# Expert router logits: the projection weight tile padded from 36 to 40 columns, with the matmul and add that use it

A Trainium2 kernel in Tile, reviewed for correctness before it was run.

## The reference

~~~python
import math
import jax, jax.numpy as jnp
from jax import lax
import numpy as np
D_MODEL = 1024
BATCH = 1
SEQ = 512
DEPTH = 1
CHUNK = 64
D_CONV = 1024
CONV_WIDTH = 3
HEAD_DIM = 64
N_HEADS = 16
D_ATT = N_HEADS * HEAD_DIM
Q_BLOCK = 128
N_GROUPS = 4
EXPERTS_PER_GROUP = 8
N_EXPERTS = N_GROUPS * EXPERTS_PER_GROUP
TOP_K = 2
D_EXPERT = 512
MOE_BLOCK = 256
EPS = 1e-6
SPLITS = (D_CONV, D_CONV, D_CONV, D_ATT, D_ATT, D_ATT, N_HEADS, D_MODEL, D_MODEL)
D_IN_PROJ = sum(SPLITS)
kernel_name = "hybrid_conv_fox_hiermoe_block"
def rmsnorm(x, g):
    xf = x.astype(jnp.float32)
    y = xf * lax.rsqrt(jnp.mean(xf * xf, axis=-1, keepdims=True) + EPS)
    return (y * g.astype(jnp.float32)).astype(x.dtype)
def split_cols(p):
    idx = np.cumsum(np.array(SPLITS))[:-1].tolist()
    return jnp.split(p, idx, axis=-1)
def short_conv(b, c, u, conv_w, conv_b):
    S = u.shape[1]
    z = c * u
    zp = jnp.pad(z, ((0, 0), (CONV_WIDTH - 1, 0), (0, 0)))
    acc = conv_b
    for i in range(CONV_WIDTH):
        acc = acc + conv_w[i] * zp[:, i:i + S]
    return b * acc
def forgetting_attention(q, k, v, f_logit, b_forget):
    B, S, H, dh = q.shape
    log_f = jax.nn.log_sigmoid(f_logit.astype(jnp.float32) + b_forget.astype(jnp.float32))
    cum = jnp.transpose(jnp.cumsum(log_f, axis=1), (0, 2, 1))
    scale = 1.0 / math.sqrt(dh)
    outs = []
    for qb in range(S // Q_BLOCK):
        qs, qe = qb * Q_BLOCK, (qb + 1) * Q_BLOCK
        qblk = q[:, qs:qe]
        kp, vp = k[:, :qe], v[:, :qe]
        s = jnp.einsum('bqhd,bkhd->bhqk', qblk, kp).astype(jnp.float32) * scale
        s = s + (cum[:, :, qs:qe, None] - cum[:, :, None, :qe])
        t_pos = jnp.arange(qs, qe)[:, None]
        s_pos = jnp.arange(qe)[None, :]
        s = jnp.where(s_pos <= t_pos, s, -jnp.inf)
        p = jax.nn.softmax(s, axis=-1).astype(v.dtype)
        outs.append(jnp.einsum('bhqk,bkhd->bqhd', p, vp))
    return jnp.concatenate(outs, axis=1)
def token_mixer(h, w_in, conv_w, conv_b, b_forget, w_conv_out, w_att_out, w_out):
    B, S, _ = h.shape
    proj = h @ w_in
    cb, cc, cu, q, k, v, f_logit, g_conv, g_att = split_cols(proj)
    y_conv = short_conv(cb, cc, cu, conv_w, conv_b) @ w_conv_out
    o = forgetting_attention(q.reshape(B, S, N_HEADS, HEAD_DIM),
                             k.reshape(B, S, N_HEADS, HEAD_DIM),
                             v.reshape(B, S, N_HEADS, HEAD_DIM),
                             f_logit, b_forget)
    y_att = o.reshape(B, S, D_ATT) @ w_att_out
    m = jax.nn.sigmoid(g_conv) * y_conv + jax.nn.sigmoid(g_att) * y_att
    return m @ w_out
def hier_moe(h, w_router_group, w_router_expert, w_e_gate, w_e_up, w_e_down):
    B, S, D = h.shape
    T = B * S
    hf = h.reshape(T, D)
    pg = jax.nn.softmax((hf @ w_router_group).astype(jnp.float32), axis=-1)
    g_val, g_idx = lax.top_k(pg, 1)
    le = jnp.einsum('td,gde->tge', hf, w_router_expert).astype(jnp.float32)
    le_sel = jnp.take_along_axis(le, g_idx[:, :, None], axis=1)[:, 0]
    pe = jax.nn.softmax(le_sel, axis=-1)
    e_val, e_idx = lax.top_k(pe, TOP_K)
    e_val = e_val / jnp.sum(e_val, axis=-1, keepdims=True)
    w_tok = (g_val * e_val).astype(h.dtype)
    expert = (g_idx * EXPERTS_PER_GROUP + e_idx).astype(jnp.int32)
    A = T * TOP_K
    flat_e = expert.reshape(A)
    flat_w = w_tok.reshape(A)
    flat_tok = jnp.arange(A, dtype=jnp.int32) // TOP_K
    order = jnp.argsort(flat_e)
    sorted_e = flat_e[order]
    counts = jnp.bincount(flat_e, length=N_EXPERTS)
    padded = (counts + MOE_BLOCK - 1) // MOE_BLOCK * MOE_BLOCK
    start_sorted = jnp.cumsum(counts) - counts
    end_padded = jnp.cumsum(padded)
    start_padded = end_padded - padded
    rank = jnp.arange(A, dtype=jnp.int32) - start_sorted[sorted_e]
    dest = start_padded[sorted_e] + rank
    n_rows = A + N_EXPERTS * MOE_BLOCK
    n_blocks = n_rows // MOE_BLOCK
    row_tok = jnp.zeros((n_rows,), jnp.int32).at[dest].set(flat_tok[order])
    row_w = jnp.zeros((n_rows,), h.dtype).at[dest].set(flat_w[order])
    block_e = jnp.minimum(
        jnp.searchsorted(end_padded, jnp.arange(n_blocks) * MOE_BLOCK, side='right'),
        N_EXPERTS - 1).astype(jnp.int32)
    x_rows = hf[row_tok].reshape(n_blocks, MOE_BLOCK, D)
    def expert_block(args):
        xb, e = args
        a = xb @ w_e_gate[e]
        u = xb @ w_e_up[e]
        return (jax.nn.silu(a) * u) @ w_e_down[e]
    y_rows = lax.map(expert_block, (x_rows, block_e)).reshape(n_rows, D)
    y = jax.ops.segment_sum(y_rows * row_w[:, None], row_tok, num_segments=T)
    return y.reshape(B, S, D)
def setup_inputs(seed: int = 0) -> dict:
    key = jax.random.key(seed)
    ks = jax.random.split(key, 20)
    f32 = jnp.float32
    nrm = lambda k, shape, fan: jax.random.normal(k, shape, f32) * (fan ** -0.5)
    return {
        "x": jax.random.normal(ks[0], (BATCH, SEQ, D_MODEL), f32),
        "norm_mix_g": 1.0 + 0.02 * jax.random.normal(ks[1], (D_MODEL,), f32),
        "w_in": nrm(ks[2], (D_MODEL, D_IN_PROJ), D_MODEL),
        "conv_w": nrm(ks[3], (CONV_WIDTH, D_CONV), CONV_WIDTH),
        "conv_b": 0.01 * jax.random.normal(ks[4], (D_CONV,), f32),
        "b_forget": jax.random.uniform(ks[5], (N_HEADS,), f32, 1.0, 6.0),
        "w_conv_out": nrm(ks[6], (D_CONV, D_MODEL), D_CONV),
        "w_att_out": nrm(ks[7], (D_ATT, D_MODEL), D_ATT),
        "w_out": nrm(ks[8], (D_MODEL, D_MODEL), D_MODEL),
        "norm_ffn_g": 1.0 + 0.02 * jax.random.normal(ks[9], (D_MODEL,), f32),
        "w_router_group": nrm(ks[10], (D_MODEL, N_GROUPS), D_MODEL),
        "w_router_expert": nrm(ks[11], (N_GROUPS, D_MODEL, EXPERTS_PER_GROUP), D_MODEL),
        "w_e_gate": nrm(ks[12], (N_EXPERTS, D_MODEL, D_EXPERT), D_MODEL),
        "w_e_up": nrm(ks[13], (N_EXPERTS, D_MODEL, D_EXPERT), D_MODEL),
        "w_e_down": nrm(ks[14], (N_EXPERTS, D_EXPERT, D_MODEL), D_EXPERT),
        "norm_final_g": 1.0 + 0.02 * jax.random.normal(ks[15], (D_MODEL,), f32),
    }
def reference(x, norm_mix_g, w_in, conv_w, conv_b, b_forget, w_conv_out, w_att_out, w_out,
              norm_ffn_g, w_router_group, w_router_expert, w_e_gate, w_e_up, w_e_down,
              norm_final_g):
    for _ in range(DEPTH):
        x = x + token_mixer(rmsnorm(x, norm_mix_g), w_in, conv_w, conv_b, b_forget,
                            w_conv_out, w_att_out, w_out)
        x = x + hier_moe(rmsnorm(x, norm_ffn_g), w_router_group, w_router_expert,
                         w_e_gate, w_e_up, w_e_down)
    return rmsnorm(x, norm_final_g)
_drawn_inputs = setup_inputs
def setup_inputs(seed=0):
    import zlib
    import numpy as np
    out = dict(_drawn_inputs(seed))
    spreads = {}
    factors = {'conv_b': 4.929, 'norm_final_g': 2.864}
    for name, (base, spread) in spreads.items():
        noise = np.random.default_rng([zlib.crc32(name.encode()), seed]).standard_normal(out[name].shape)
        drawn = base * np.exp(spread * noise) if base else spread * noise
        out[name] = __import__('jax').numpy.asarray(drawn.astype(out[name].dtype))
    for name, factor in factors.items():
        out[name] = (out[name] * factor).astype(out[name].dtype)
    return out
~~~

## The kernel before

This version read memory that it had not written, or went out of bounds:

~~~text
RuntimeError: Attempt to read data for psum tensor plb0_5074 (id: 264) accessed memory that's potentially conflicting with
  - pt2_4970 (line 485, id: 257)
~~~

Parts that the change does not touch are left out, as marked.

~~~python
import math
from contextlib import ExitStack
from itertools import islice
import numpy as np
import concourse.bass as bass
import concourse.bacc as _bacc
import concourse.tile as _tile
from concourse import bass_utils, mybir
from concourse.masks import make_identity
from concourse._compat import with_exitstack
F32 = mybir.dt.float32
F32R = mybir.dt.float32r
BF = mybir.dt.bfloat16
I32 = mybir.dt.int32
U32 = mybir.dt.uint32
AF = mybir.ActivationFunctionType
ALU = mybir.AluOpType
AX = mybir.AxisListType
PSUM = bass.MemoryType.PSUM
DRAM = bass.MemoryType.DRAM
P = 128
T = 512
D = 1024
NK = D // P
NTB = T // P
NH = 16
DH = 64
EPS = 1e-6
CW = 256
NEG = -1e30
BIG = 1 << 16
NB_B = 6
NHALF, XHALF = 5, 1
GRP = 3
GROUPS = [3] * 9 + [2, 1, 1, 1]
ORDER = [p + 16 * j for p in range(16) for j in range(2)]
COL_B, COL_C, COL_U = 0, 1024, 2048
COL_Q, COL_K, COL_V = 3072, 4096, 5120
COL_F, COL_GC, COL_GA = 6144, 6160, 7184
@with_exitstack
def block_kernel(ctx, tc, x, norm_mix_g, w_in, conv_w, conv_b, b_forget, w_conv_out,
# ... lines 42 to 46 left out
    const = ctx.enter_context(tc.tile_pool(name="const", bufs=1))
    dram = ctx.enter_context(tc.tile_pool(name="dram", bufs=1, space=DRAM))
    identf = const.tile([P, P], F32, name="identf")
    make_identity(nc, identf)
    identb = const.tile([P, P], BF, name="identb")
    nc.vector.tensor_copy(identb, identf)
    maskb = const.tile([P, P], BF, name="maskb")
# ... lines 54 to 56 left out
    eps_t = const.tile([P, 1], F32, name="eps_t")
    nc.vector.memset(eps_t, EPS)
    wraw = ctx.enter_context(tc.tile_pool(name="wraw", bufs=2))
    whl = ctx.enter_context(tc.tile_pool(name="whl", bufs=NHALF))
    ph1 = ExitStack()
    hpool = ph1.enter_context(tc.tile_pool(name="hpool", bufs=1))
    psp = ph1.enter_context(tc.tile_pool(name="psp", bufs=2, space=PSUM))
# ... lines 64 to 66 left out
    HK = NK // 2
    def half(name, pool=whl):
        return (pool.tile([P, HK * CW], F32R, tag="whi", name=f"whi_{name}"),
                pool.tile([P, HK * CW], F32R, tag="wlo", name=f"wlo_{name}"))
    def load_w(src, name):
        n = src.shape[-1]
        raw = wraw.tile([P, NK, CW], F32, tag="wraw", name=f"raw_{name}")
        nc.sync.dma_start(raw[:, :, :n], src.rearrange("(k p) f -> p k f", p=P))
        res = ([], [])
        for i in range(2):
            hl = [t.rearrange("p (k f) -> p k f", k=HK) for t in half(f"{name}_{i}")]
            split(raw[:, i * HK:(i + 1) * HK, :n], hl[0][:, :, :n], hl[1][:, :, :n])
            for r, t in zip(res, hl):
                r.append(t)
        return res
    def blk(t, k, sl):
        return t[k // HK][:, k % HK, sl] if isinstance(t, list) else t[:, k, sl]
    def mm3(ps, lhs, rhs, lsl, rsl):
        i = 0
        for k in range(NK):
            for a, b in ((0, 0), (0, 1), (1, 0)):
                nc.tensor.matmul(ps, blk(lhs[a], k, lsl), blk(rhs[b], k, rsl),
                                 start=i == 0, stop=i == 3 * NK - 1)
                i += 1
    hT = (hpool.tile([P, NK, T], F32R, name="hT_hi"), hpool.tile([P, NK, T], F32R, name="hT_lo"))
    def rsqrt(dst, ss, pool):
        n = ss.shape[-1]
        v = pool.tile([P, n], F32, tag="rs_v", name="rs_v")
        nc.vector.tensor_scalar(v, ss, 1.0 / D, EPS, op0=ALU.mult, op1=ALU.add)
        vh = pool.tile([P, n], F32, tag="rs_h", name="rs_h")
        nc.vector.tensor_scalar_mul(vh, v, -0.5)
        y = pool.tile([P, n], F32, tag="rs_y", name="rs_y")
# ... lines 99 to 101 left out
        t = pool.tile([P, n], F32, tag="rs_t", name="rs_t")
# ... lines 103 to 105 left out
    NV = 4 * NK
    cols = const.tile([P, NV], F32, name="cols")
    pre = {}
    with tc.tile_pool(name="s0", bufs=2, side="right") as s0:
        gmix = s0.tile([P, D], F32, name="gmix", bufs=1)
        nc.scalar.dma_start(gmix, norm_mix_g.rearrange("(o d) -> o d", o=1).to_broadcast([P, D]))
        vrow = s0.tile([NV, P], F32, name="vrow", bufs=1)
        for i in range(3):
            nc.gpsimd.dma_start(vrow[i * NK:(i + 1) * NK], conv_w[i].rearrange("(k p) -> k p", p=P))
        nc.gpsimd.dma_start(vrow[3 * NK:4 * NK], conv_b.rearrange("(k p) -> k p", p=P))
        xs = []
        for tb in range(NTB):
            xt = s0.tile([P, D], F32, name=f"xt{tb}", bufs=1)
# ... lines 119 to 122 left out
        for tb in range(NTB):
            ss = s0.tile([P, 1], F32, tag="ss", name="ss")
            sq = s0.tile([P, D], F32, tag="sq", name="sq")
            nc.scalar.activation(sq, xs[tb], AF.Square, accum_out=ss)
            rstd = s0.tile([P, 1], F32, tag="rstd", name="rstd")
            rsqrt(rstd, ss, s0)
            xn = s0.tile([P, D], F32, tag="xn", name="xn")
            nc.vector.scalar_tensor_tensor(xn, xs[tb], rstd, gmix, op0=ALU.mult, op1=ALU.mult)
            for k4 in range(2):
                pt = psp.tile([P, 4, P], F32, tag="proj", name="pt")
                for k in range(4):
                    kk = 4 * k4 + k
                    nc.tensor.transpose(pt[:, k], xn[:, kk * P:(kk + 1) * P], identf)
                ks, ts_ = slice(4 * k4, 4 * k4 + 4), slice(tb * P, (tb + 1) * P)
                nc.scalar.activation(hT[0][:, ks, ts_], pt, AF.Copy)
                nc.vector.tensor_sub(hT[1][:, ks, ts_], pt, hT[0][:, ks, ts_].bitcast(F32))
        pv = psp.tile([P, T], F32, tag="proj", name="pv")
        nc.tensor.transpose(pv[:, :NV], vrow, identf[:NV, :NV])
        nc.vector.tensor_copy(cols, pv[:, :NV])
    ncd = dram.tile([NH, T], F32, name="ncd")
    with tc.tile_pool(name="fp", bufs=1) as fp:
        wf = load_w(w_in[:, COL_F:COL_F + NH], "f")
        bf_ = fp.tile([NH, 1], F32, name="bf_")
        nc.scalar.dma_start(bf_, b_forget.rearrange("(h o) -> h o", o=1))
        pf = psp.tile([P, T], F32, tag="proj", name="pf")
        mm3(pf[:NH], wf, hT, slice(0, NH), slice(0, T))
        z = fp.tile([NH, T], F32, name="z")
        nc.vector.tensor_scalar_add(z, pf[:NH], bf_)
        az = fp.tile([NH, T], F32, name="az")
        nc.scalar.activation(az, z, AF.Abs)
        e = fp.tile([NH, T], F32, name="e")
        nc.scalar.activation(e, az, AF.Exp, scale=-1.0)
        e2 = fp.tile([NH, T], F32, name="e2")
        nc.vector.tensor_scalar_add(e2, e, 2.0)
        nc.vector.reciprocal(e2, e2)
        s = fp.tile([NH, T], F32, name="s")
        nc.vector.tensor_mul(s, e, e2)
        s2 = fp.tile([NH, T], F32, name="s2")
        nc.vector.tensor_mul(s2, s, s)
        acc = fp.tile([NH, T], F32, name="acc")
# ... lines 163 to 167 left out
        nlf = fp.tile([NH, T], F32, name="nlf")
        nc.vector.scalar_tensor_tensor(nlf, z, 0.0, acc, op0=ALU.min, op1=ALU.subtract)
        cum = fp.tile([NH, T], F32, name="cum")
        zero = fp.tile([NH, T], F32, name="zero")
        nc.vector.memset(zero, 0.0)
        nc.vector.tensor_tensor_scan(cum, nlf, zero, 0.0, op0=ALU.add, op1=ALU.add)
        ncum = fp.tile([NH, T], F32, name="ncum")
        nc.vector.tensor_scalar_mul(ncum, cum, -1.0)
        nc.scalar.dma_start(ncd, ncum)
    opool = ph1.enter_context(tc.tile_pool(name="opool", bufs=1))
    NSG = 2
    sgp = opool.tile([P, NSG, T], F32, name="sgp")
    def gate_units():
        for fb in range(NSG):
            if fb % 2 == 0:
                w = load_w(w_in[:, COL_GA + fb * P:COL_GA + fb * P + CW], f"ga{fb}")
            ps = psp.tile([P, T], F32, tag="proj", name=f"pga{fb}")
# ... lines 185 to 187 left out
    oT = (opool.tile([P, NK, T], F32R, tag="ohi", name="oT_hi"),
          opool.tile([P, NK, T], F32R, tag="olo", name="oT_lo"))
    PT_OFF = (0, 512, 896, 1152)
    PT_Q0 = (0, 128, 256, 256)
    P_OFF = (0, 128, 384, 768)
    with tc.tile_pool(name="att", bufs=2, side="right") as att, \
            tc.tile_pool(name="ps_s", bufs=2, space=PSUM) as ps_s, \
            tc.tile_pool(name="ps_t", bufs=2, space=PSUM) as ps_t, \
            tc.tile_pool(name="ps_o", bufs=2, space=PSUM) as ps_o:
        zt = att.tile([P, P], F32, name="zt", bufs=1)
        nc.vector.memset(zt, 0.0)
        PTs = []
        for i in range(2):
            pr = (att.tile([P, 1408], F32R, name=f"PThi{i}", bufs=1),
                  att.tile([P, 1408], F32R, name=f"PTlo{i}", bufs=1))
# ... lines 203 to 207 left out
        def proj_v(g):
            w = pre["v"] if g == 0 else load_w(w_in[:, COL_V + g * CW:COL_V + (g + 1) * CW], f"v{g}")
            for j in range(2):
                vv[2 * g + j] = [att.tile([P, NTB, P], F32R, tag=f"v{a}", name=f"v{a}{2 * g + j}", bufs=3)
                                 for a in ("hi", "lo")]
            for t2 in range(2):
                ps = psp.tile([P, 2, CW], F32, tag="proj", name=f"psv{g}_{t2}")
# ... lines 215 to 223 left out
        def proj_qk(g):
            for nm, c0 in (("q", COL_Q), ("k", COL_K)):
                w = load_w(w_in[:, c0 + g * CW:c0 + (g + 1) * CW], f"{nm}{g}")
                for j in range(2):
                    pair = 2 * g + j
                    ps = psp.tile([P, T], F32, tag="proj", name=f"ps{nm}{pair}")
                    mm3(ps, w, hT, slice(j * P, (j + 1) * P), slice(0, T))
                    hi = att.tile([P, T], F32R, tag=f"{nm}hi", name=f"{nm}hi{pair}", bufs=4)
                    lo = att.tile([P, T], F32R, tag=f"{nm}lo", name=f"{nm}lo{pair}", bufs=4)
# ... lines 233 to 242 left out
        def scores(h):
# ... lines 244 to 246 left out
            nct = att.tile([P, T], F32, tag="nct", name=f"nct{h}")
            nc.scalar.dma_start(nct, ncd[h:h + 1].to_broadcast([P, T]))
            Pt = att.tile([P, 1280], F32, tag="P", name=f"P{h}")
            mx = att.tile([P, NTB], F32, tag="mx", name=f"mx{h}")
            sm = att.tile([P, NTB], F32, tag="sm", name=f"sm{h}")
            for qb in range(NTB):
                kw = (qb + 1) * P
                n = max(kw, 256)
                ps = ps_s.tile([P, T], F32, tag="s", name=f"s{h}_{qb}")
                qs = slice(qb * P, (qb + 1) * P)
                for i, (a, b) in enumerate(((0, 0), (0, 1), (1, 0))):
                    nc.tensor.matmul(ps[:, :n], q[a][rows, qs], k[b][rows, :n], start=i == 0, stop=False)
                nc.tensor.matmul(ps[:, qs], identb, maskb, start=False, stop=True)
                nc.vector.tensor_tensor_reduce(Pt[:, P_OFF[qb]:P_OFF[qb] + kw], ps[:, :kw], nct[:, :kw],
                                               1.0, NEG, ALU.add, ALU.max, mx[:, qb:qb + 1])
# ... lines 262 to 273 left out
        def transp(h):
            Pt = st.pop(h)
            PT = PTs[h % 2]
            for kb in range(NTB):
                ps = ps_t.tile([P, T], F32, tag="t", name=f"t{h}_{kb}")
                n = (NTB - kb) * P
                for qb in range(kb, NTB):
                    nc.tensor.transpose(ps[:, (qb - kb) * P:(qb - kb + 1) * P],
                                        Pt[:, P_OFF[qb] + kb * P:P_OFF[qb] + (kb + 1) * P], identf)
                o = PT_OFF[kb] + (P if kb == 3 else 0)
                nc.scalar.activation(PT[0][:, o:o + n], ps[:, :n], AF.Copy)
                nc.vector.tensor_sub(PT[1][:, o:o + n], ps[:, :n], PT[0][:, o:o + n].bitcast(F32))
        def pvmm(h):
            pair, r = h // 2, (h % 2) * DH
            v = vv[pair]
            PT = PTs[h % 2]
            po = ps_o.tile([P, T], F32, tag="o", name=f"o{h}")
            for kb in range(NTB):
                q0 = PT_Q0[kb]
                n = T - q0
                for i, (a, b) in enumerate(((0, 0), (0, 1), (1, 0))):
                    nc.tensor.matmul(po[:, q0:], v[a][:, kb],
                                     PT[b][:, PT_OFF[kb]:PT_OFF[kb] + n],
                                     start=kb == 0 and i == 0, stop=kb == NTB - 1 and i == 2)
            rows = slice(r, r + DH)
            nc.scalar.activation(oT[0][rows, pair], po[rows], AF.Copy)
            nc.vector.tensor_sub(oT[1][rows, pair], po[rows], oT[0][rows, pair].bitcast(F32))
        def step(gen):
            try:
                next(gen)
            except StopIteration:
                pass
        for _ in gen_proj(0):
            pass
        scores(0)
        for g in range(4):
            gen = gen_proj(g + 1) if g < 3 else gate_units()
            for i in range(4):
                h = 4 * g + i
                step(gen)
                if i < 3:
                    scores(h + 1)
                else:
                    for _ in gen:
                        pass
                    if g < 3:
                        scores(h + 1)
                transp(h)
                if i < 3:
                    step(gen)
                pvmm(h)
    x2p = ctx.enter_context(tc.tile_pool(name="x2p", bufs=1, side="right"))
    rt = ctx.enter_context(tc.tile_pool(name="rt", bufs=1, side="right"))
    h2d = dram.tile([T, D], F32, name="h2d")
    gffn = rt.tile([P, D], F32, name="gffn")
    nc.sync.dma_start(gffn, norm_ffn_g.rearrange("(o d) -> o d", o=1).to_broadcast([P, D]))
    wr = rt.tile([P, NK, 36], F32, name="wr")
    gcol = rt.tile([P, NK], F32, name="gcol")
    nc.gpsimd.dma_start(gcol, norm_ffn_g.rearrange("(k p) -> p k", p=P))
    nc.gpsimd.dma_start(wr[:, :, 32:36], w_router_group.rearrange("(k p) g -> p k g", p=P))
    for g in range(4):
        nc.gpsimd.dma_start(wr[:, :, 8 * g:8 * g + 8], w_router_expert[g].rearrange("(k p) e -> p k e", p=P))
    for k in range(NK):
        nc.vector.tensor_scalar_mul(wr[:, k], wr[:, k], gcol[:, k:k + 1])
    iot512 = rt.tile([P, T], F32, name="iot512")
    iotf = iot512[:, 0:P]
    vhl = rt.tile([P, NTB, 2, 16], F32, name="vhl")
    onesb = rt.tile([P, P], BF, name="onesb")
    nc.vector.memset(onesb, 1.0)
    trib = rt.tile([P, P], BF, name="trib")
    nc.gpsimd.affine_select(out=trib, in_=onesb, pattern=[[1, P]], compare_op=ALU.is_gt,
                            fill=0.0, base=0, channel_multiplier=-1)
    gl = rt.tile([P, NTB, 4], F32, name="gl")
    mg8s = rt.tile([P, NTB, 8], F32, name="mg8s")
    me8s = rt.tile([P, NTB, 8], F32, name="me8s")
    ngm = rt.tile([P, NTB], F32, name="ngm")
    sg = rt.tile([P, NTB], F32, name="sg")
    cnt = rt.tile([P, 32], F32, name="cnt")
    cmi = rt.tile([P, 1], I32, name="cmi")
    Mb = rt.tile([P, NTB, 32], BF, name="Mb")
    M12s = rt.tile([P, NTB, 2, 32], F32, name="M12s")
    A12 = rt.tile([P, NTB, 2, P], BF, name="A12")
    rks = rt.tile([P, NTB, 2], F32, name="rks")
    e16s = rt.tile([P, NTB, 2], F32, name="e16s")
    rs2 = rt.tile([P, NTB], F32, name="rs2")
    sst = rt.tile([P, NTB, 4], F32, name="sst")
    vf = rt.tile([P, 16], F32, name="vf")
    gf = rt.tile([P, 16], F32, name="gf")
    gidx = rt.tile([P, 16], I32, name="gidx")
    with tc.tile_pool(name="mga", bufs=1, side="right") as mga:
        mT = (mga.tile([P, NK, T], F32R, name="mT_hi"), mga.tile([P, NK, T], F32R, name="mT_lo"))
        with tc.tile_pool(name="mg", bufs=2, side="right") as mg, \
                tc.tile_pool(name="ps_m", bufs=4, space=PSUM) as ps_m:
            ioti = mg.tile([P, T], I32, tag="sg", name="ioti")
            nc.gpsimd.iota(ioti, pattern=[[1, T]], base=0, channel_multiplier=0)
            nc.vector.tensor_copy(iot512, ioti)
            vi = mg.tile([P, NTB], I32, name="vi", bufs=1)
            nc.gpsimd.iota(vi, pattern=[[P, NTB]], base=0, channel_multiplier=1)
            vs = mg.tile([P, 2, NTB], I32, name="vs", bufs=1)
# ... lines 373 to 377 left out
            m = x2p.tile([P, NK, T], F32, tag="x2", name="m")
            def gated(w_src, src, col, last):
                for c in range(D // CW):
# ... lines 381 to 383 left out
                    for j in range(2):
                        fb = 2 * c + j
                        sl = slice(j * P, (j + 1) * P)
                        if last or fb >= NSG:
                            pg = ps_m.tile([P, T], F32, tag="m", name=f"pg{col}_{fb}")
                            mm3(pg, wg, hT, sl, slice(0, T))
                            sg = mg.tile([P, T], F32, tag="sg", name=f"sg{col}_{fb}")
# ... lines 391 to 393 left out
                        py = ps_m.tile([P, T], F32, tag="m", name=f"py{col}_{fb}")
# ... lines 395 to 402 left out
            tT = (opool.tile([P, NK, T], F32R, tag="ohi", name="tT_hi"),
                  opool.tile([P, NK, T], F32R, tag="olo", name="tT_lo"))
            for c in range(D // CW):
                pcs = {}
                for nm, col in (("c", COL_C), ("u", COL_U), ("b", COL_B)):
                    w = load_w(w_in[:, col + c * CW:col + (c + 1) * CW], f"{nm}{c}")
                    for j in range(2):
                        fb = 2 * c + j
                        ps = ps_m.tile([P, T], F32, tag="m", name=f"p{nm}{fb}")
                        mm3(ps, w, hT, slice(j * P, (j + 1) * P), slice(0, T))
                        if nm == "c":
                            cs = mg.tile([P, T], F32, tag="cs", name=f"cs{fb}")
                            nc.scalar.activation(cs, ps, AF.Copy)
                            pcs[j] = cs
                        elif nm == "u":
                            zz = mg.tile([P, T + 2], F32, tag="zz", name=f"zz{fb}")
                            nc.vector.memset(zz[:, 0:2], 0.0)
                            nc.vector.tensor_mul(zz[:, 2:], ps, pcs[j])
                            acc = mg.tile([P, T], F32, tag="acc", name=f"acc{fb}")
                            cw = [cols[:, i * NK + fb:i * NK + fb + 1] for i in range(3)]
                            cb = cols[:, 3 * NK + fb:3 * NK + fb + 1]
                            nc.scalar.activation(acc, zz[:, 0:T], AF.Identity, bias=cb, scale=cw[0])
                            for i in (1, 2):
# ... lines 426 to 434 left out
        wrawb = ctx.enter_context(tc.tile_pool(name="wrawb", bufs=NB_B))
        whx = ctx.enter_context(tc.tile_pool(name="whx", bufs=XHALF))
        xtp = ctx.enter_context(tc.tile_pool(name="xtp", bufs=1))
        ring = [wrawb] * NB_B + [wraw] * 2
        nchunk = [0]
        def chunk(src, name):
            pool = ring[nchunk[0] % len(ring)]
            nchunk[0] += 1
            raw = pool.tile([P, NK * CW], F32, tag="wraw", name=f"raw_{name}")
# ... lines 444 to 467 left out
        x2 = x2p.tile([P, NTB, D], F32, tag="x2", name="x2")
        with tc.tile_pool(name="xo", bufs=2, side="right") as xo_, \
                tc.tile_pool(name="ps_a", bufs=3, space=PSUM) as ps_a, \
                tc.tile_pool(name="ps_b", bufs=4, space=PSUM) as ps_b, \
                tc.tile_pool(name="ps_c", bufs=2, space=PSUM) as ps_c:
            NCH = D // CW
            x2T = [xtp.tile([P, 2, T], F32, tag=f"xt{c}", name=f"x2T{c}") for c in range(NCH)]
            la = xo_.tile([40, T], F32, name="la", bufs=1)
            nc.vector.memset(la[32:40], NEG)
            def x2_block(c, tb, w):
                cs = slice(c * CW, (c + 1) * CW)
                ps = ps_a.tile([P, CW], F32, tag="a", name=f"px{c}_{tb}")
                mm3(ps, mT, w, slice(tb * P, (tb + 1) * P), slice(0, CW))
                nc.vector.tensor_add(x2[:, tb, cs], ps, x2[:, tb, cs])
                sq = xo_.tile([P, CW], F32, tag="sq", name="sq2")
                nc.scalar.activation(sq, x2[:, tb, cs], AF.Square, accum_out=sst[:, tb, c:c + 1])
            def x2_transp(c, tb):
                pt = ps_b.tile([P, 2, P], F32, tag="b", name="pt2")
                for k in range(2):
                    nc.tensor.transpose(pt[:, k], x2[:, tb, c * CW + k * P:c * CW + (k + 1) * P], identf)
                nc.scalar.activation(x2T[c][:, :, tb * P:(tb + 1) * P], pt, AF.Copy)
            def gain_rows(tb, c0, c1):
                nc.vector.tensor_mul(h2s[tb][:, c0:c1], x2[:, tb, c0:c1], gffn[:, c0:c1])
            def norm_rows(tb):
                ss = xo_.tile([P, 1], F32, tag="ss2", name="ss2")
                nc.vector.reduce_sum(ss, sst[:, tb], axis=AX.X)
                rsqrt(rs2[:, tb:tb + 1], ss, xo_)
                h2 = h2s[tb]
                nc.scalar.activation(h2, h2, AF.Copy, scale=rs2[:, tb:tb + 1])
                nc.scalar.dma_start(h2d[tb * P:(tb + 1) * P], h2)
                nc.vector.scalar_tensor_tensor(ngm[:, tb:tb + 1], mg8s[:, tb, 0:1], -1.0, rs2[:, tb:tb + 1],
                                               op0=ALU.mult, op1=ALU.mult)
                eg = xo_.tile([P, 4], F32, tag="eg", name="eg")
                nc.scalar.activation(eg, gl[:, tb], AF.Exp, bias=ngm[:, tb:tb + 1], scale=rs2[:, tb:tb + 1],
                                     accum_out=sg[:, tb:tb + 1])
            xgs = []
            pslot = ps_c.tile([P, 32], F32, tag="slot", name="pslot", bufs=1)
            def route(t0, n):
                tt = slice(t0, t0 + n)
                ts_ = slice(t0 * P, (t0 + n) * P)
                def small(shape, name, dt=F32):
                    return xo_.tile([P] + shape, dt, tag=f"{name}{n}", name=f"{name}_{t0}", bufs=1)
                pb = ps_b.tile([40, n * P], F32, tag="b", name=f"plb{t0}")
                for k in range(HK, NK):
                    nc.tensor.matmul(pb[0:36], wr[:, k], x2T[k // 2][:, k % 2, ts_], start=k == HK, stop=k == NK - 1)
                lt = xo_.tile([40, n * P], F32, tag=f"lt{n}", name=f"lt{t0}", bufs=1)
                nc.vector.tensor_add(lt[0:32], pb[0:32], la[0:32, ts_])
                nc.vector.tensor_add(lt[32:40], pb[32:40], la[32:40, ts_])
                pl = ps_b.tile([P, n, 40], F32, tag="b", name=f"pl{t0}")
                for i in range(n):
                    nc.tensor.transpose(pl[:, i], lt[:, i * P:(i + 1) * P], identf[:40, :40])
                mg8, gi8 = mg8s[:, tt], small([n, 8], "gi8", U32)
                for i in range(n):
                    nc.vector.max(mg8[:, i], pl[:, i, 32:40])
                    nc.vector.max_index(gi8[:, i], mg8[:, i], pl[:, i, 32:40])
                gif = small([n, 1], "gif")
                nc.vector.tensor_copy(gif, gi8[:, :, 0:1])
                pen = small([n, 4], "pen")
                nc.vector.tensor_tensor(pen, iotf[:, 0:4].unsqueeze(1).to_broadcast([P, n, 4]),
                                        gif.to_broadcast([P, n, 4]), op=ALU.not_equal)
                lem = small([n, 4, 8], "lem")
                for i in range(n):
                    nc.vector.scalar_tensor_tensor(lem[:, i], pen[:, i].unsqueeze(2).to_broadcast([P, 4, 8]), NEG,
                                                   pl[:, i, 0:32].rearrange("p (g e) -> p g e", g=4),
                                                   op0=ALU.mult, op1=ALU.add)
                me8, ei8 = me8s[:, tt], small([n, 8], "ei8", U32)
                for i in range(n):
                    li = lem[:, i].rearrange("p g e -> p (g e)")
                    nc.vector.max(me8[:, i], li)
                    nc.vector.max_index(ei8[:, i], me8[:, i], li)
                eif = small([n, 2], "eif")
                nc.vector.tensor_copy(eif, ei8[:, :, 0:2])
                M12 = M12s[:, tt]
                nc.vector.tensor_tensor(M12.rearrange("p n c e -> p (n c) e"),
                                        iotf[:, 0:32].unsqueeze(1).to_broadcast([P, 2 * n, 32]),
                                        eif.rearrange("p n c -> p (n c)").unsqueeze(2).to_broadcast([P, 2 * n, 32]),
                                        op=ALU.is_equal)
                nc.vector.tensor_add(Mb[:, tt], M12[:, :, 0], M12[:, :, 1])
                pr = ps_b.tile([P, n, 32], F32, tag="b", name=f"pr{t0}")
                for i in range(n):
                    for t in range(t0 + i):
                        nc.tensor.matmul(pr[:, i], onesb, Mb[:, t], start=t == 0, stop=False)
                    nc.tensor.matmul(pr[:, i], trib, Mb[:, t0 + i], start=t0 + i == 0, stop=True)
                hb = small([n, 2], "hb")
                nc.vector.tensor_scalar(hb, eif, 16.0, None, op0=ALU.is_ge)
                e16 = e16s[:, tt]
                nc.vector.scalar_tensor_tensor(e16, hb, -16.0, eif, op0=ALU.mult, op1=ALU.add)
                B = small([n, 2, 32], "B", BF)
# ... lines 556 to 567 left out
                sl, inb = small([n, 2], "sl"), small([n, 2], "inb")
                nc.vector.scalar_tensor_tensor(sl, hb, float(DH), rk, op0=ALU.mult, op1=ALU.add)
                nc.vector.tensor_scalar(inb, rk, float(DH), None, op0=ALU.is_lt)
                for i in range(n):
                    for c in range(2):
                        tb = t0 + i
                        nc.vector.tensor_scalar(A12[:, tb, c], iotf, sl[:, i, c:c + 1], inb[:, i, c:c + 1],
                                                op0=ALU.is_equal, op1=ALU.mult)
                        nc.tensor.matmul(pslot, A12[:, tb, c], B[:, i, c],
                                         start=tb == 0 and c == 0, stop=tb == NTB - 1 and c == 1)
                nc.vector.tensor_copy(gl[:, tt], pl[:, :, 32:36])
            def load_o(c):
                return c, load_w(w_out[:, c * CW:(c + 1) * CW], f"o{c}")
            def block(o, tb):
                x2_block(o[0], tb, o[1])
            for tb in range(NTB):
                nc.sync.dma_start(x2[:, tb], x[tb * P:(tb + 1) * P])
            for c in range(2):
                o = load_o(c)
                for tb in range(NTB):
                    block(o, tb)
                    if c > 0 or tb > 0:
                        x2_transp(c if tb > 0 else c - 1, (tb - 1) % NTB)
            o2 = load_o(2)
            o3 = load_o(3)
            prefetch(8)
            h2s = {}
            for tb in range(NTB):
                block(o2, tb)
                h2s[tb] = xo_.tile([P, D], F32, tag="h2", name="h2")
                gain_rows(tb, 0, 3 * CW)
                if tb == 0:
                    x2_transp(1, NTB - 1)
                    pa = ps_b.tile([36, T], F32, tag="b", name="pla")
                    for k in range(HK):
                        nc.tensor.matmul(pa, wr[:, k], x2T[k // 2][:, k % 2], start=k == 0, stop=k == HK - 1)
                    nc.vector.tensor_copy(la[0:36], pa)
                    for i in range(2):
                        xg = xtp.tile([P, D], F32, tag=f"xt{i}", name=f"xg{i}")
                        nc.gpsimd.memset(xg, 0.0)
                        xgs.append(xg)
                else:
                    x2_transp(3, tb - 1)
                block(o3, tb)
                gain_rows(tb, 3 * CW, D)
                x2_transp(2, tb)
                if tb == 2:
                    route(0, 2)
                    norm_rows(0)
                    norm_rows(1)
                if tb == 3:
                    route(2, 1)
                    norm_rows(2)
            x2_transp(3, 3)
            route(3, 1)
            norm_rows(3)
            pc = ps_b.tile([P, 32], F32, tag="b", name="pc")
            for tb in range(NTB):
                nc.tensor.matmul(pc, onesb, Mb[:, tb], start=tb == 0, stop=tb == NTB - 1)
            nc.vector.tensor_copy(cnt, pc)
            cmx = xo_.tile([P, 1], F32, name="cmx", bufs=1)
            nc.vector.reduce_max(cmx, cnt, axis=AX.X)
            nc.vector.tensor_copy(cmi, cmx)
            nc.vector.tensor_scalar(vf, pslot[:, 0:16], 256.0, float(BIG), op0=ALU.mult, op1=ALU.add)
            nc.vector.tensor_add(gidx, pslot[:, 16:32], vf)
            nc.vector.tensor_add(gf, pslot[:, 16:32], vf)
    mo = ctx.enter_context(tc.tile_pool(name="mo", bufs=2, side="right"))
    ps_x = ctx.enter_context(tc.tile_pool(name="ps_x", bufs=2, space=PSUM))
    ps_g = ctx.enter_context(tc.tile_pool(name="ps_g", bufs=2, space=PSUM))
    ps_y = ctx.enter_context(tc.tile_pool(name="ps_y", bufs=2, space=PSUM))
    ps_k = ctx.enter_context(tc.tile_pool(name="ps_k", bufs=2, space=PSUM))
# ... lines 639 to 644 left out
    def make_xT(p):
        XT = mo.tile([P, NK, 2, P], F32R, tag="XT", name=f"XT{p}")
        for k4 in range(2):
            pt = ps_x.tile([P, 4, 2, DH], F32, tag="x", name=f"pxt{p}_{k4}")
            for k in range(4):
                kk = 4 * k4 + k
                nc.tensor.transpose(pt[:, k], xgs[p % 2][:, kk * P:(kk + 1) * P], identf)
            s = slice(4 * k4, 4 * k4 + 4)
            nc.scalar.activation(XT[:, s, :, 0:DH], pt, AF.Copy)
# ... lines 654 to 657 left out
    gfd = mo.tile([P, 32], F32, name="gfd", bufs=1)
    wsl = mo.tile([DH, 32], F32, name="wsl", bufs=1)
    wts = mo.tile([P, 2, NTB], F32, name="wts", bufs=1)
    wtd = dram.tile([2 * T, 1], F32, name="wtd")
    def token_weights():
        def tiny(name, n=NTB, dt=F32):
            return mo.tile([P, n], dt, name=name, bufs=1)
# ... lines 665 to 675 left out
    def slot_weights():
# ... lines 677 to 679 left out
        w3 = mo.tile([P, 3, 2, NTB], F32, name="w3", bufs=1)
        wb = mo.tile([P, 2, NTB], BF, name="wb", bufs=1)
        r = mo.tile([P, 2, NTB], F32, name="wr_", bufs=1)
# ... lines 683 to 689 left out
        pw = ps_y.tile([P, 48], F32, tag="y", name="pw")
        for tb in range(NTB):
            for c in range(2):
                B3 = mo.tile([P, 3, 16], BF, tag="B3", name="B3")
                nc.vector.scalar_tensor_tensor(B3, iotf[:, 0:16].unsqueeze(1).to_broadcast([P, 3, 16]),
                                               e16s[:, tb, c:c + 1],
                                               w3[:, :, c, tb].unsqueeze(2).to_broadcast([P, 3, 16]),
                                               op0=ALU.is_equal, op1=ALU.mult)
                nc.tensor.matmul(pw, A12[:, tb, c], B3.rearrange("p a b -> p (a b)"),
                                 start=tb == 0 and c == 0, stop=tb == NTB - 1 and c == 1)
        ws_ = mo.tile([P, 16], F32, name="ws_", bufs=1)
# ... lines 701 to 706 left out
    def y_tile(name):
        i = ny[0] % (GRP + 2)
        ny[0] += 1
        if i < GRP:
            return mo.tile([P, D], F32R, tag="Y", name=name, bufs=GRP)
        return xtp.tile([P, D], F32R, tag=f"xt{i - GRP + 2}", name=name)
# ... lines 713 to 719 left out
    def up_mm(ps, hl, i, XT, j):
        for k in range(2):
            for n in range(2):
                nc.tensor.matmul(ps, XT[:, 2 * i + k, j], hl[n][:, k],
                                 start=i == 0 and k == 0 and n == 0, stop=i == 3 and k == 1 and n == 1)
    def fold(ps, name):
        t = mo.tile([DH, T], F32, tag="t" + name, name="t" + name, bufs=1)
# ... lines 727 to 729 left out
    def transpose_h(h):
        hTt = mo.tile([P, 4, DH], F32, tag="hTe", name="hTe")
        pt = ps_x.tile([P, 4, DH], F32, tag="x", name="pht")
        for f in range(4):
            nc.tensor.transpose(pt[:, f], h[:, f * P:(f + 1) * P], identf[:DH, :DH])
        nc.scalar.activation(hTt, pt, AF.Copy)
        return hTt
    def down_mm(hTt, raws, n):
        py = ps_y.tile([DH, T], F32, tag="y", name="py")
        for f in range(4):
            nc.tensor.matmul(py, hTt[:, f], raws[f // 2][:, f % 2, n * T:(n + 1) * T],
                             start=f == 0, stop=f == 3)
        return py
# ... lines 743 to 748 left out
    def slot_map(e):
        S = mo.tile([P, T], F32R, tag="S", name=f"S{e}", bufs=GRP + 2)
        nc.vector.tensor_scalar(S, iot512, gfd[:, e:e + 1], None, op0=ALU.is_equal)
        return S
    def combine_unit(group, u):
        tb, ns = u // 2, slice(u % 2 * T, (u % 2 + 1) * T)
        ps = ps_k.tile([P, T], F32, tag="k", name="pk")
        for i, (S, Y) in enumerate(group):
            nc.tensor.matmul(ps, S[:, tb * P:(tb + 1) * P], Y[:, ns],
                             start=i == 0, stop=i == len(group) - 1)
        nc.vector.tensor_add(x2[:, tb, ns], ps, x2[:, tb, ns])
    def final(tb):
        ss = mo.tile([P, 1], F32, tag="ss", name="ss")
        o = mo.tile([P, D], F32, tag="XT", name="fo")
# ... lines 763 to 766 left out
    def load_gfin():
        gfin = xtp.tile([P, D], F32, tag="xt0", name="gfin")
        nc.gpsimd.dma_start(gfin, norm_final_g.rearrange("(o d) -> o d", o=1).to_broadcast([P, D]))
        return gfin
    ovs = dram.tile([1024, 1], I32, name="ovs")
    eidd = dram.tile([16, 1], I32, name="eidd")
    def ov_tables():
        def tiny(name, shape, dt=F32):
            return mo.tile(shape, dt, name=name, bufs=1)
# ... lines 776 to 819 left out
    def ov_loop(novi):
# ... lines 821 to 823 left out
        with tc.For_i(0, nov, 1) as o:
            def tiny(name, dt=F32):
                return mo.tile([DH, 1], dt, name="o_" + name, bufs=1)
            si = tiny("si", I32)
            nc.gpsimd.dma_start(si, ovs[bass.ds(o * DH, DH)])
            ei = mo.tile([1, 1], I32, name="o_ei", bufs=1)
# ... lines 830 to 837 left out
            xo = mo.tile([DH, D], F32, tag="Y", name="o_x", bufs=GRP)
# ... lines 839 to 845 left out
            So = mo.tile([DH, T], F32, tag="S", name="o_S", bufs=GRP + 2)
            nc.vector.tensor_scalar(So, iot512[:DH], gff, None, op0=ALU.is_equal)
            xT = mo.tile([P, NK, DH], F32, tag="S", name="o_xT", bufs=GRP + 2)
            for k4 in range(2):
                pt = ps_x.tile([P, 4, DH], F32, tag="x", name="pto")
                for k in range(4):
                    nc.tensor.transpose(pt[:, k], xo[:, (4 * k4 + k) * P:(4 * k4 + k + 1) * P], identf[:DH, :DH])
                nc.vector.tensor_copy(xT[:, 4 * k4:4 * k4 + 4], pt)
            def wload(src, i):
                raw = mo.tile([P, NK * CW], F32, tag="XT", name="raw_o")
# ... lines 856 to 860 left out
            for src in (w_e_gate, w_e_up):
                ps = ps_g.tile([P, T], F32, tag="g", name="pso")
                for i in range(2):
                    w = wload(src, i)
                    for k in range(4):
                        nc.tensor.matmul(ps[:DH], xT[:, 4 * i + k], w[:, k],
                                         start=i == 0 and k == 0, stop=i == 1 and k == 3)
                t = mo.tile([DH, T], F32, tag="ta" if src is w_e_gate else "tu", name="to", bufs=1)
# ... lines 869 to 871 left out
            yo = mo.tile([DH, D], F32, tag="Y", name="o_y", bufs=GRP)
# ... lines 873 to 877 left out
            for tb in range(NTB):
                for n in range(2):
                    ns = slice(n * T, (n + 1) * T)
                    ps = ps_k.tile([P, T], F32, tag="k", name="pko")
                    nc.tensor.matmul(ps, So[:, tb * P:(tb + 1) * P], yo[:, ns], start=True, stop=True)
                    nc.vector.tensor_add(x2[:, tb, ns], ps, x2[:, tb, ns])
    def take():
# ... lines 885 to 890 left out
    with tc.manual_schedule():
# ... lines 892 to 897 left out
        for n, e in enumerate(ORDER):
            j, p = n % 2, n // 2
            XT = XTs[p]
# ... lines 901 to 906 left out
            pg = ps_g.tile([P, T], F32, tag="g", name=f"pg{e}")
# ... lines 908 to 920 left out
            if prev is not None:
                ep = prev[0]
                Y = y_tile(f"Y{ep}")
# ... lines 924 to 933 left out
            if prev is not None:
                py = down_mm(hTt, raws, 1)
                S = slot_map(ep)
# ... lines 937 to 945 left out
            pu = ps_g.tile([P, T], F32, tag="g", name=f"pu{e}")
# ... lines 947 to 965 left out
        Y = y_tile("Yl")
        S = slot_map(prev[0])
# ... lines 968 to 974 left out
_INS = ["x", "norm_mix_g", "w_in", "conv_w", "conv_b", "b_forget", "w_conv_out", "w_att_out", "w_out",
        "norm_ffn_g", "w_router_group", "w_router_expert", "w_e_gate", "w_e_up", "w_e_down",
        "norm_final_g"]
_OUTS = [((1, 512, 1024), "float32")]
def kernel(**inputs):
# ... lines 980 to 986 left out
    for name in _INS:
        a = _np.ascontiguousarray(inputs[name])
        arrays[f"in_{name}_dram"] = a
        args.append(nc.dram_tensor(f"in_{name}_dram", a.shape, _mybir.dt.from_np(a.dtype), kind="ExternalInput").ap())
    for i, (shape, dtype) in enumerate(_OUTS):
        dt = _mybir.dt.from_np(_np.dtype(dtype))
        args.append(nc.dram_tensor(f"out_{i}_dram", shape, dt, kind="ExternalOutput").ap())
# ... lines 994 to 998 left out
~~~

## The change

The router adds two half-contraction logit sums, `la` and a PSUM tile `pb`, and transposes 40 rows so that the group maximum sees eight entries. The padding rows of `pb` should now come from the matmul itself. For that, `wr` gets four zero columns, the second-half matmul fills all 40 rows, and one add over 40 partitions replaces two partial adds. The padding rows keep the value `NEG` that `la` supplies, and the first-half matmul still uses the 36 real columns.

~~~diff
--- before.py
+++ after.py
@@ -326,16 +326,17 @@
     rt = ctx.enter_context(tc.tile_pool(name="rt", bufs=1, side="right"))
     h2d = dram.tile([T, D], F32, name="h2d")
     gffn = rt.tile([P, D], F32, name="gffn")
     nc.sync.dma_start(gffn, norm_ffn_g.rearrange("(o d) -> o d", o=1).to_broadcast([P, D]))
-    wr = rt.tile([P, NK, 36], F32, name="wr")
+    wr = rt.tile([P, NK, 40], F32, name="wr")
+    nc.vector.memset(wr[:, :, 36:40], 0.0)
     gcol = rt.tile([P, NK], F32, name="gcol")
     nc.gpsimd.dma_start(gcol, norm_ffn_g.rearrange("(k p) -> p k", p=P))
     nc.gpsimd.dma_start(wr[:, :, 32:36], w_router_group.rearrange("(k p) g -> p k g", p=P))
     for g in range(4):
         nc.gpsimd.dma_start(wr[:, :, 8 * g:8 * g + 8], w_router_expert[g].rearrange("(k p) e -> p k e", p=P))
     for k in range(NK):
-        nc.vector.tensor_scalar_mul(wr[:, k], wr[:, k], gcol[:, k:k + 1])
+        nc.vector.tensor_scalar_mul(wr[:, k, 0:36], wr[:, k, 0:36], gcol[:, k:k + 1])
     iot512 = rt.tile([P, T], F32, name="iot512")
     iotf = iot512[:, 0:P]
     vhl = rt.tile([P, NTB, 2, 16], F32, name="vhl")
     onesb = rt.tile([P, P], BF, name="onesb")
@@ -508,12 +509,11 @@
                 def small(shape, name, dt=F32):
                     return xo_.tile([P] + shape, dt, tag=f"{name}{n}", name=f"{name}_{t0}", bufs=1)
                 pb = ps_b.tile([40, n * P], F32, tag="b", name=f"plb{t0}")
                 for k in range(HK, NK):
-                    nc.tensor.matmul(pb[0:36], wr[:, k], x2T[k // 2][:, k % 2, ts_], start=k == HK, stop=k == NK - 1)
+                    nc.tensor.matmul(pb, wr[:, k], x2T[k // 2][:, k % 2, ts_], start=k == HK, stop=k == NK - 1)
                 lt = xo_.tile([40, n * P], F32, tag=f"lt{n}", name=f"lt{t0}", bufs=1)
-                nc.vector.tensor_add(lt[0:32], pb[0:32], la[0:32, ts_])
-                nc.vector.tensor_add(lt[32:40], pb[32:40], la[32:40, ts_])
+                nc.vector.tensor_add(lt, pb, la[:, ts_])
                 pl = ps_b.tile([P, n, 40], F32, tag="b", name=f"pl{t0}")
                 for i in range(n):
                     nc.tensor.transpose(pl[:, i], lt[:, i * P:(i + 1) * P], identf[:40, :40])
                 mg8, gi8 = mg8s[:, tt], small([n, 8], "gi8", U32)
@@ -599,9 +599,9 @@
                 if tb == 0:
                     x2_transp(1, NTB - 1)
                     pa = ps_b.tile([36, T], F32, tag="b", name="pla")
                     for k in range(HK):
-                        nc.tensor.matmul(pa, wr[:, k], x2T[k // 2][:, k % 2], start=k == 0, stop=k == HK - 1)
+                        nc.tensor.matmul(pa, wr[:, k, 0:36], x2T[k // 2][:, k % 2], start=k == 0, stop=k == HK - 1)
                     nc.vector.tensor_copy(la[0:36], pa)
                     for i in range(2):
                         xg = xtp.tile([P, D], F32, tag=f"xt{i}", name=f"xg{i}")
                         nc.gpsimd.memset(xg, 0.0)
~~~

## The check

The check is the build for the chip, then a run in the instruction-level simulator with its race detector on. The run must end, and the outputs must be finite and agree with the reference within bounds. The ways it can end:

A. it passes
B. a data race: two accesses to the same memory (SBUF, PSUM or DRAM) that nothing orders, a PSUM bank conflict among them
C. a semaphore race: a wait that different increments can meet, or an increment or clear that is not ordered with a wait and can change what the wait sees
D. deadlock or hang: instructions wait on each other for ever, whether the build finds the cycle, the simulator stops, or the run times out
E. NaN or inf turns up in an output or on the way
F. wrong values: finite, but they differ from the reference by more than the check allows
G. a read of memory that was never written or still holds another tile's data, or an access out of bounds
H. the build refuses the kernel: no space, an operand or instruction that the hardware rules do not allow, or a check of the builder such as low-precision accumulation
I. the chip stops the program with an error

## The review, before the run

**The earlier read, `pb`.** The old matmul wrote `pb[0:36]` while an add read `pb[32:40]`. Rows 36 to 39 of the slot therefore still held a `pt2` tile. Now `nc.tensor.matmul(pb, wr[:, k], ...)` has a stationary operand of [128, 40] and a moving operand of [128, n*128]. It writes all of [40, n*128], which is exactly what `tensor_add(lt, pb, la[:, ts_])` reads. This holds for n = 2 (`route(0, 2)`) and for n = 1 (`route(2, 1)`, `route(3, 1)`). `start=k == HK` opens each group and `stop=k == NK - 1` closes it, with one group per bank.

**`wr`.** Columns 0:32 come from four expert DMAs, 32:36 from the group DMA, and 36:40 from the new memset, so every byte is written. The scaling now touches `wr[:, k, 0:36]` only. Tile orders it after the DMAs and orders the matmuls after both the scaling and the memset. The memset and the DMAs share no bytes.

**`la`.** `memset(la[32:40], NEG)` is followed by `tensor_copy(la[0:36], pa)`. Rows 36 to 39 stay at NEG and rows 0 to 35 hold the first-half sums. All 40 rows and 512 columns are written before `la[:, ts_]` is read. `pa` is [36, T] and its operand is now `wr[:, k, 0:36]`, so the shapes agree.

**Values.** Padding rows are 0 plus -1e30, which is finite. They pass through an fp32 transpose into `pl[:, i]`, where `max` over `pl[:, i, 32:40]` sees four real logits and four NEG entries. Only index 0 of the group result is used, so tied padding does no harm. `gl` copies 32:36 only, so the padding never reaches the exponential.

**Operand rules.** The new add starts at partition 0 on `lt`, `pb` and `la`. Only one input is in PSUM. An output of 40 partitions by at most 256 fp32 fits one bank.

**PSUM banks and slots.** `ps_a` takes 3, `ps_b` 4 and `pslot` 1, which makes 8 as before. No tile is added to tag "b". In a route call, `pb` is finished after the add, `pl` lives to the `gl` copy, and `pr` needs one more slot.

**`h2`, two slots.** `h2s[2]` is first written by `gain_rows(2, ...)`, ahead of `norm_rows(0)` in the code. Neither `route(0, 2)` nor `norm_rows(0)` depends on `h2s[2]`, so they can be scheduled first and free the slot. The earlier version built with the same structure.

**Other groups.** `pslot` stays open across three route calls but has its own bank. The groups in `pr` run one after another, each with its own start, so clearing the bits of a finished group is harmless.

**x2T readiness.** Before `route(0, 2)`, chunks 2 and 3 of blocks 0 and 1 are transposed by `x2_transp(2, tb)` and `x2_transp(3, tb - 1)`. Blocks 2 and 3 are likewise ready for their routes. `xg0` and `xg1` take over `xt0` and `xt1` only after `pa` has read them.

**SBUF space.** `wr` grows from 1152 to 1280 bytes per partition, and `rt` stays open to the end. From the visible tiles, the output-projection phase holds roughly 194 KB in long-lived pools plus about 16 KB in `xo_`, against about 212,800 usable bytes. That leaves around 3 KB. The expert phase is also close to full, and some of its tiles are not shown, so its slack cannot be computed exactly. An extra 128 bytes very probably fits.

**Least trusted.** The expert phase deserves the least trust. The earlier run stopped in the router, so that run did not vouch for the gather, the combine or the overflow loop. The SBUF margin there is also unproven. Nothing in the visible code of that phase depends on the changed shapes.

Chances: A 80%, B 2%, C 1%, D 2%, E 1%, F 6%, G 4%, H 3%, I 1%.

Forecast: A

## The result

The version passed the check.

## Why

**The fault before the change.** The earlier run stopped on a read of `plb0`, which is the `pb` tile of `route(0, 2)`, against `pt2`. Both tiles come from `ps_b` under tag `"b"`. The old matmul wrote `pb[0:36]`, while `nc.vector.tensor_add(lt[32:40], pb[32:40], la[32:40, ts_])` also read rows 36 to 39. No instruction had written those four rows of the new tile, so the bytes still belonged to `pt2`.

**The repair.** `nc.tensor.matmul(pb, wr[:, k], ...)` now takes a 40-column stationary operand. It writes [40, n*128], which is all that `nc.vector.tensor_add(lt, pb, la[:, ts_])` reads. This holds for n = 2 and n = 1, so it covers all three route calls. `start=k == HK` and `stop=k == NK - 1` bracket one group of four matmuls in the tile. Tile orders the add after that group and frees the slot after the add.

**The zero columns.** `nc.vector.memset(wr[:, :, 36:40], 0.0)` writes what the wider operand now reads. The DMAs fill columns 0:36, and the scaling is confined to `wr[:, k, 0:36]`. Without the memset, the matmul would have read columns that nothing had written for this tile: the simulator fills memory never written with NaN and refuses most reads of bytes that still belong to an earlier tile (not run). Scaling all 40 columns would have been harmless after the memset, because zero times a finite gain is zero.

**The padding value.** The matmul gives 0 in rows 36 to 39, and `nc.vector.memset(la[32:40], NEG)` supplies -1e30 there. The later `tensor_copy(la[0:36], pa)` overwrites only rows 32 to 35 of that memset. The padding must lose the group maximum. If `la` held 0 there, a token whose four group logits were all negative would pick an index from 4 to 7. `pen` would then be 1 for all four groups and add `NEG` to every expert logit, so the expert choice would be lost (not run).

**The other user of `wr`.** `pa` is still [36, T]. Its operand was narrowed to `wr[:, k, 0:36]` in the same change. Left as `wr[:, k]`, a 40-column operand would have met a 36-row output (not run).

**Space and slots.** `wr` grows by 128 bytes per partition, and the pass shows that this fits. The change adds no PSUM tile. `ps_a`, `ps_b` and `pslot` still take 3 + 4 + 1 banks.

**`h2` slots.** `h2` has two slots. `gain_rows(2, ...)` first writes the third `h2` tile and stands in the code before `norm_rows(0)`, which is the last user of the first tile. Nothing in `route(0, 2)` or `norm_rows(0)` needs the third tile, so that work can go ahead. The earlier version got through the build and into `route(0, 2)` with the same arrangement.

**What the evidence does not settle.** No run isolates one edit, such as the memset alone. How many trips the overflow loop made is not shown. The SBUF margin left and the distance of the outputs from the bounds are not shown either.

## On a chip

A chip run is not shown. Expert choice hangs on comparing logits that lie downstream of exponentials, and the Trainium skill's page "ScalarE: Activation LUTs" measures `exp` off by up to 165 ULP on trn2. Whether a near tie would fall the same way on a chip as in the simulator is open.

## The review in hindsight

The forecast was right. The deciding step was to match written rows against read rows: the matmul "writes all of [40, n*128], which is exactly what `tensor_add(lt, pb, la[:, ts_])` reads". The review checked this for both widths of `route`. It then traced the new operand back to its writers: five DMAs for columns 0:36 and the memset for 36:40.

It also followed the padding forward to `max` and noted that only index 0 is used. It did not say what would happen if padding won, which is the reason `NEG` has to stay in `la`.

The least trust went to the expert phase, on the sound ground that the earlier run had stopped in the router and vouched for nothing after it. The pass now covers that phase, except that the number of overflow trips is not shown. The space estimate was made from visible tiles and marked as uncertain, and the build accepted the extra 128 bytes. No real flaw is found in the argument.

## What to carry to other kernels

When a read covers padding rows of a reused PSUM slot, compare the rows written with the rows read, because the slot's bytes may still belong to an earlier tile. If an operand is widened to fill those rows, find the writer of each new column and check every other user of that operand in the same change. Then follow the padding value to its consumer and confirm that it cannot win a maximum.
